# A change to a kernel

A Trainium2 kernel in raw Bass. Each change is traced through the code before it is run; then its result is given, and at the end why.

## The inputs

From the reference program:

~~~python
D_MODEL = 1024
BATCH = 1
SEQ = 256
DEPTH = 2
N_MEM = 256
N_EVEN = (DEPTH + 1) // 2
N_ODD = DEPTH // 2
EPS = 1e-6
ROPE_THETA = 10000.0
GLA_HEADS = 4
GLA_DK = D_MODEL // 16
GLA_DV = D_MODEL // 8
GLA_GATE_RANK = 16
GLA_TAU = 16.0
GLA_CHUNK = 64
SB_HEADS = 8
SB_DH = D_MODEL // 16
SB_Q_BLOCK = 128
MOBA_HEADS = 8
MOBA_DH = D_MODEL // 16
MOBA_BLOCK = 256
MOBA_TOPK = 3
MOBA_Q_BLOCK = 64
RG_WIDTH = D_MODEL // 2
RG_BLOCKS = 8
RG_BDIM = RG_WIDTH // RG_BLOCKS
RG_CONV = 4
RG_C = 8.0
XA_HEADS = 4
XA_DH = D_MODEL // 8
PEER_HEADS = 8
PEER_NKEYS = 128
PEER_N = PEER_NKEYS * PEER_NKEYS
PEER_DQ = D_MODEL // 4
PEER_TOPK = 16
PEER_T_BLOCK = 128
EVEN_WIDTHS = (GLA_HEADS * GLA_DK, GLA_HEADS * GLA_DK, GLA_HEADS * GLA_DV, GLA_HEADS * GLA_DV,
               GLA_GATE_RANK, SB_HEADS * SB_DH, SB_HEADS * SB_DH, SB_HEADS * SB_DH)
EVEN_IN = sum(EVEN_WIDTHS)
EVEN_OUT = GLA_HEADS * GLA_DV + SB_HEADS * SB_DH
ODD_IN = sum(ODD_WIDTHS)
~~~

The reference program's inputs, by name, type and shape:

~~~text
x: float32 [1, 256, 1024]
mem: float32 [1, 256, 1024]
positions: int32 [1, 256]
ev_norm: float32 [1, 1024]
ev_w_in: float32 [1, 1024, 3088]
ev_gla_gate_up: float32 [1, 16, 256]
ev_gla_gate_b: float32 [1, 256]
ev_gla_out_norm: float32 [1, 128]
ev_w_out: float32 [1, 1024, 1024]
od_norm: float32 [1, 1024]
od_w_in: float32 [1, 1024, 2560]
od_q_norm: float32 [1, 64]
od_k_norm: float32 [1, 64]
od_conv_w: float32 [1, 4, 512]
od_conv_b: float32 [1, 512]
od_gate_a_w: float32 [1, 8, 64, 64]
od_gate_a_b: float32 [1, 512]
od_gate_x_w: float32 [1, 8, 64, 64]
od_gate_x_b: float32 [1, 512]
od_lambda: float32 [1, 512]
od_w_out: float32 [1, 1024, 1024]
xa_norm: float32 [2, 1024]
xa_mem_norm: float32 [2, 1024]
xa_wq: float32 [2, 1024, 512]
xa_wkv: float32 [2, 1024, 1024]
xa_q_norm: float32 [2, 128]
xa_k_norm: float32 [2, 128]
xa_wo: float32 [2, 512, 1024]
ffn_norm: float32 [2, 1024]
peer_wq: float32 [2, 1024, 2048]
peer_subkeys: float32 [2, 8, 2, 128, 128]
peer_u: float32 [2, 16384, 1024]
peer_v: float32 [2, 16384, 1024]
~~~

## The kernel

This version passes the check below. Parts that the changes do not touch are left out, as marked.

~~~python
import math
from contextlib import ExitStack
import concourse.bass as bass
import numpy as np
from concourse import mybir
D = 1024
T = 256
M = 256
P = 128
KC = D // P
TT = T // P
LAYERS = 2
BANKS = 8
BANK = 512
EPS = 1e-6
LN_SET = 5
EXP_LN_SET = 6
GLA_H, GLA_DK, GLA_DV, GLA_RANK, GLA_TAU = 4, 64, 128, 16, 16.0
GLA_CHUNK = 64
SB_H, SB_D = 8, 64
MO_H, MO_D = 8, 64
RG_W, RG_CONV, RG_C = 512, 4, 8.0
RG_B = 64
XA_H, XA_D = 4, 128
PE_H, PE_K, PE_KEYS, PE_DQ = 8, 16, 128, 128
EXPERTS = PE_KEYS * PE_KEYS
PAIRS = PE_H * PE_K
EV = dict(gq=0, gk=256, gv=512, gr=1024, gg=1536, sq=1552, sk=2064, sv=2576)
OD = dict(mq=0, mk=512, mv=1024, rx=1536, rg=2048)
RING = 4
BLOCK = 4096
VECS = {}
# ... lines 33 to 39 left out
NVEC = sum(n for _, n in VECS.values())
LEVELS = [P >> i for i in range(8)]
CONSTS = {}
# ... lines 43 to 46 left out
NCONST = sum(n for _, n in CONSTS.values())
G = 8
TURNS = T // G
RECTS = ((0, 1, 16, 0), (1, 3, 8, 16), (4, 4, 4, 40), (8, 8, 1, 56))
CANDS = 64
LATE_EXP = 4
LATE_FLIP = 6
LATE_IN = 8
def constants():
    c = np.zeros((P, NCONST), np.float32)
    def put(name, a):
        at, n = CONSTS[name]
        c[:, at:at + n] = np.asarray(a, np.float32).reshape(P, n)
# ... lines 60 to 77 left out
def picks():
    p, f = np.arange(3 * G)[:, None], np.arange(G * P)[None, :]
    return (p // 3 == f // P).astype(np.dtype("bfloat16"))
def weight_blocks(d):
    def cols(w, at, n=512):
        return w[:, at:at + n].rearrange("(k p) n -> p k n", p=P)
    out = []
    def keys(l):
        out.append((f"xk{l}", cols(d[f"xa_wkv{l}"], 0), f"xk{l}.1"))
    def rest(l):
        out.append((f"xv{l}", cols(d[f"xa_wkv{l}"], 512), f"xv{l}.1"))
        out.append((f"xq{l}", cols(d[f"xa_wq{l}"], 0), f"xq{l}.1"))
        out.append((f"xo{l}", cols(d[f"xa_wo{l}"], 0, 1024), f"xo{l}.3"))
        for b in range(4):
            out.append((f"pq{l}{b}", cols(d[f"peer_wq{l}"], 512 * b), f"pq{l}.{2 * b + 1}"))
            if b == 0:
                out.append((f"sub{l}", d["subkeys"][l], f"ps{l}.7"))
    out.append(("ev_qk", cols(d["ev_w_in"], EV["gq"]), "gk"))
    out.append(("ev_gv", cols(d["ev_w_in"], EV["gv"]), "gv1"))
    for n in ("sq", "sk", "sv", "gr"):
        out.append((f"ev_{n}", cols(d["ev_w_in"], EV[n]), f"{n}1"))
    keys(0)
    out += [(f"ev_out{b}", cols(d["ev_w_out"], 512 * b), f"ev_out{2 * b + 1}") for b in range(2)]
    rest(0)
    for n, last in (("mq", "mqk1"), ("mk", "mqk3"), ("rx", "rx1"), ("mv", "mv1"), ("rg", "rg1")):
        out.append((f"od_{n}", cols(d["od_w_in"], OD[n]), last))
    keys(1)
    out += [(f"od_out{b}", cols(d["od_w_out"], 512 * b), f"od_out{2 * b + 1}") for b in range(2)]
    rest(1)
    return out
XA_LAG, SB_LAG, MO_LAG = 2, 2, 2
LEVEL_FILL = ["sq0", "sq1", "sk0", "sk1", "sv0", "sv1", "gr0", "gr1"]
KEY_STEPS = (1, 3, 5, 7)
def psum_jobs():
    jobs = []
    def attention(score, flip, mix, heads, per_mix, lag, fill):
        for h in range(heads + lag + 1):
            if h < heads:
                jobs.append(f"{score}{h}")
            if 0 <= h - lag < heads:
                jobs.append(f"{flip}{h - lag}")
            if h - lag - 1 >= 0 and (h - lag - 1) % per_mix == 0:
                jobs.append(f"{mix}{(h - lag - 1) // per_mix}")
            jobs.extend(fill.get(h, []))
    def projection(name, norm, after):
        jobs.extend([f"{name}0", f"{name}1", f"norm_{norm}", f"{name}2", f"{name}3"] + after)
    def cross(l):
        jobs.extend(f"xq{l}.{i}" for i in range(2))
        jobs.append(f"xv{l}.1")
        jobs.extend(f"xqn{l}.{i}" for i in range(2))
        attention(f"xs{l}.", f"xt{l}.", f"xm{l}.", XA_H, 1, XA_LAG, {})
        projection(f"xo{l}.", f"ffn{l}", [])
    def peer(l):
        for g in range(4):
            jobs.extend([f"pq{l}.{2 * g}", f"pq{l}.{2 * g + 1}", f"xr{l}.{g}", f"ps{l}.{g}", f"ps{l}.{4 + g}"])
        jobs.append(f"pt{l}")
    jobs.extend(["norm_ev", "gq", "gk", "gg", "gate", "gv0", "gv1", "norm_mem"])
    for i in range(len(LEVELS) + 1):
        jobs.extend([f"lev{i}.0", f"lev{i}.1"])
        jobs.extend(LEVEL_FILL[i:i + 1])
    jobs.extend(["glao0", "glao1"])
    attention("sbz", "sbr", "sbo", SB_H, 2, SB_LAG, {KEY_STEPS[0]: ["glan0", "glan1", "xk0.0"], KEY_STEPS[2]: ["xk0.1"]})
    jobs.extend(["xkn0.0", "xkn0.1"])
    projection("ev_out", "xa0", ["xv0.0"])
    cross(0)
    peer(0)
    jobs.append("norm_od")
    jobs.extend(f"mqk{i}" for i in range(4))
    jobs.append("rx0")
    jobs.extend(f"mqkn{i}" for i in range(4))
    jobs.extend(["rx1", "mv0"])
    jobs.extend(f"rot{i}" for i in range(4))
    jobs.extend(["mv1", "rg0", "rg1"])
    jobs.extend(f"rgate{i}" for i in range(4))
    attention("ms", "mt", "mm", MO_H, 2, MO_LAG, {KEY_STEPS[0]: ["xk1.0"], KEY_STEPS[2]: ["xk1.1"]})
    jobs.extend(["xkn1.0", "xkn1.1"])
    projection("od_out", "xa1", ["xv1.0"])
    cross(1)
    peer(1)
    return {name: n for n, name in enumerate(jobs)}
def trunk(nc, d, out_d):
    F, I32, U32, BF = mybir.dt.float32, mybir.dt.int32, mybir.dt.uint32, mybir.dt.bfloat16
    ACT, ALU, AX = mybir.ActivationFunctionType, mybir.AluOpType, mybir.AxisListType
    X = AX.X
    JOB = psum_jobs()
    BLOCKS = weight_blocks(d)
    AT = {name: b for b, (name, _, _) in enumerate(BLOCKS)}
    with ExitStack() as ctx:
        def sb(name, shape, dt=F):
            return ctx.enter_context(nc.sbuf_tensor(name, shape, dt))
        def sem(name):
            return ctx.enter_context(nc.semaphore(name))
        xT = sb("xT", [P, KC, T])
        hT = sb("hT", [P, KC, T])
# ... lines 172 to 198 left out
        def const(name):
            at, n = CONSTS[name]
            return cst[:, at:at + n]
        def vec(name):
            at, n = VECS[name]
            return vecs[:, at:at + n]
        ident, ones, head_ones = const("ident"), const("ones"), const("head_ones")
# ... lines 206 to 272 left out
        x_parts = arena[:, 12288:15360].bitcast(BF).rearrange("p (t c d) -> p t c d", c=3, d=D)
        row_turn = hT[0:3 * G, 4:KC, :].rearrange("p c t -> p (c t)").bitcast(BF).rearrange("p (i d) -> p i d", d=D)
        y_turn = hT[0:G, 0:4, :].rearrange("p c t -> p (c t)")
        x_rest = arena[:, 10240:12288].rearrange("p (n d) -> p n d", d=BANK)
        psum = ctx.enter_context(nc.psum_tensor("psum", [P, BANKS, BANK], F))
# ... lines 278 to 324 left out
        x_hi, x_mid, x_lo = sem("x_hi"), sem("x_mid"), sem("x_lo")
        x_less = sem("x_less")
        late_flipped = sem("late_flipped")
        late_in = sem("late_in")
        x_stored = sem("x_stored")
# ... lines 330 to 333 left out
        spread = sem("spread")
# ... lines 335 to 340 left out
        block = ctx.enter_context(nc.Block())
        def full(eng, name):
            n = JOB[name]
            eng.wait_ge(psum_full[n % BANKS], n // BANKS + 1)
            return psum[:, n % BANKS, :]
        def bank_free(name):
            return psum_free[JOB[name] % BANKS]
        def copied(eng, *names):
            for name in names:
                n = JOB[name]
                eng.wait_ge(psum_free[n % BANKS], n // BANKS + 1)
        def parts(name, n):
            return [f"{name}{i}" for i in range(n)]
        def pairs(ap, n=T):
            return ap[:, 0:2 * n].rearrange("p (a t) -> p a t", t=n)
        def stat(h):
            return 64 + 8 * (h % 4)
        NORM = {n: i + 1 for i, n in enumerate(["ev", "mem", "xa0", "ffn0", "od", "xa1", "ffn1"])}
        H = {n: i + 1 for i, n in enumerate(["ev", "xa0", "ffn0", "od", "xa1", "ffn1"])}
        HEAD = {"x0": 0, "m": XA_H, "x1": XA_H + MO_H}
        x_dram = nc.dram_tensor("x_parts", (LAYERS, T * 3, D), BF, kind="Internal").ap()
        def turns(engine, turn, stops=(), done=0):
            if done == 0:
                turn(0, 0)
            for stop, between in (*stops, (TURNS - 2, None)):
                with engine.Fori(done // 2, stop // 2) as n:
                    turn(2 * n + 1, 1)
                    turn(2 * n + 2, 0)
                if between:
                    between()
                done = stop
            turn(TURNS - 1, 1)
        @block.sync
        def _(sp):
            sp.dma_start(xT[:], d["xT"]).then_inc(in_x, 16)
            at, _ = CONSTS["levels"]
            sp.dma_start(cst[:, 0:at], d["consts"][:, 0:at]).then_inc(in_small, 16)
            sp.dma_start(vecs[:], d["vecs"]).then_inc(in_small, 16)
            sp.dma_start(w_gg[:], d["ev_w_in"][:, EV["gg"]:EV["gg"] + GLA_RANK]
                         .rearrange("(k p) n -> p k n", p=P)).then_inc(in_small, 16)
            sp.dma_start(gate_up[:], d["gate_up"]).then_inc(in_small, 16)
            def load(b):
                _, src, _ = BLOCKS[b]
                if b >= RING:
                    full(sp, BLOCKS[b - RING][2])
                dst = ring[:, b % RING, :]
                if len(src.shape) == 3:
                    dst = dst.rearrange("p (k n) -> p k n", n=src.shape[2])
                else:
                    dst = dst[:, 0:src.shape[1]]
                sp.dma_start(dst, src).then_inc(w_loaded[b % RING], 16)
            load(0)
            load(1)
            sp.dma_start(cst[:, at:NCONST], d["consts"][:, at:NCONST]).then_inc(in_mem, 16)
            load(2)
            sp.dma_start(memT[:], d["memT"]).then_inc(in_mem, 16)
            load(3)
            sp.dma_start(w_rg[:], d["rg_gates"]).then_inc(in_mem, 16)
            sp.dma_start(sinT[:].bitcast(I32), d["positions"].to_broadcast([P, T])).then_inc(in_mem, 16)
            sp.dma_start(pick[:], d["pick"]).then_inc(in_mem, 16)
            nxt = RING
            for l in range(LAYERS):
                last = min(AT[f"sub{l}"] + 2 * RING, len(BLOCKS))
                for b in range(nxt, last):
                    load(b)
                nxt = last
                sp.wait_ge(x_lo, 4 * (l + 1))
                for t in range(TT):
                    sp.dma_start(x_dram[l, 3 * P * t:3 * P * (t + 1), :].rearrange("(p c) d -> p c d", c=3),
                                 x_parts[:, t]).then_inc(x_stored, 16)
                sp.wait_ge(x_stored, 32 * (l + 1))
                def fetch(i, odd):
                    if not (isinstance(i, int) and i < 2):
                        sp.wait_ge(spread, G * i + (l * T - G))
                    sp.dma_start(row_turn[:, odd, :], x_dram[l, bass.ds(i * 3 * G, 3 * G), :]).then_inc(row_in[odd], 16)
                turns(sp, fetch)
            sp.wait_ge(added, LAYERS * TURNS + 1)
            sp.dma_start(out_d, xT[:]).then_inc(stored, 16)
            sp.wait_ge(stored, 16)
        @block.tensor
        def _(pe):
            seen = [0]
            def job(name):
                n = JOB[name]
                assert n == seen[0], (name, n, seen[0])
                seen[0] += 1
                if n >= BANKS:
                    pe.wait_ge(psum_free[n % BANKS], n // BANKS)
                return psum[:, n % BANKS, :], psum_full[n % BANKS]
            def weights(name, shape3=None):
                b = AT[name]
                pe.wait_ge(w_loaded[b % RING], 16 * (b // RING + 1))
                n = shape3 or 512
                return ring[:, b % RING, :].rearrange("p (k n) -> p k n", n=n)
            def mm(out, lhsT, rhs, start=True, stop=True):
                return nc.tensor.matmul(out, lhsT, rhs, start=start, stop=stop)
            def tile(o, j, w, col, rhs, nk=KC, norm=None):
                for k in range(nk):
                    if norm:
                        pe.wait_ge(h_ready, KC * (H[norm] - 1) + k + 1)
                    last = mm(o[:, j * T:(j + 1) * T], w[:, k, col:col + P], rhs[:, k, :], k == 0, k == nk - 1)
                return last
            def features(name, w, col, rhs, nk=KC, norm=None):
                o, done = job(name)
                tile(o, 0, w, col, rhs, nk, norm)
                tile(o, 1, w, col + P, rhs, nk).then_inc(done, 1)
            def rows(name, w, lhs, tile):
                o, done = job(name)
                for k in range(KC):
                    last = mm(o, lhs[:, k, tile * P:(tile + 1) * P], w[:, k, :], k == 0, k == KC - 1)
                last.then_inc(done, 1)
            def sums(o, name, quarters):
                for q in quarters:
                    pe.wait_ge(squared, 4 * (NORM[name] - 1) + q + 1)
                    for c in (2 * q, 2 * q + 1):
                        last = mm(o[:, 0:T], ones, sqb[:, c * T:(c + 1) * T], c == 0, c == KC - 1)
                return last
            def norm(name):
                o, done = job(f"norm_{name}")
                sums(o, name, range(4)).then_inc(done, 1)
            key_bank = {}
            def key_tile(l, n):
                if n == 0:
                    pe.wait_ge(mem_ready, 2 * l + 1)
                if n % 2 == 0:
                    key_bank["o"] = job(f"xk{l}.{n // 2}")
                o, done = key_bank["o"]
                last = tile(o, n % 2, weights(f"xk{l}"), n * P, hT)
                if n % 2:
                    last.then_inc(done, 1)
            def key_norms(l):
                for i in range(2):
                    pe.wait_ge(k_sq, 4 * l + i + 1)
                    o, done = job(f"xkn{l}.{i}")
                    mm(o, ones, key_tmp[l][:, 0, i * 512:(i + 1) * 512]).then_inc(done, 1)
            def attention(score, flip, mix, heads, lag, fill):
                for h in range(heads + lag + 1):
                    if h < heads:
                        score(h)
                    if 0 <= h - lag < heads:
                        flip(h - lag)
                    if h - lag - 1 >= 0:
                        mix(h - lag - 1)
                    if h in fill:
                        fill[h]()
            def projection(name, block_names, src, nk, norm_name, after):
                per = 4 // len(block_names)
                for i in range(4):
                    w = weights(block_names[i // per], 2 * P * per)
                    features(f"{name}{i}", w, 2 * P * (i % per), src, nk)
                    if i == 1:
                        o, done = job(f"norm_{norm_name}")
                    if i >= 2:
                        sums(o, norm_name, [i - 2])
                sums(o, norm_name, [2])
                after()
                sums(o, norm_name, [3]).then_inc(done, 1)
            def cross(l):
# ... lines 499 to 507 left out
                def score(h):
                    if h == 0:
                        pe.wait_ge(k_norm, 4 * l + 4)
                    o, done = job(f"xs{l}.{h}")
                    for q in range(TT):
                        last = mm(o[:, q * M:(q + 1) * M], xqT[:, h, q * P:(q + 1) * P], knT[:, h, :])
                    last.then_inc(done, 1)
                def flip(h):
                    pe.wait_ge(probs_norm, at + h + 1)
                    o, done = job(f"xt{l}.{h}")
                    for m in range(2):
                        for q in range(TT):
                            last = nc.tensor.transpose(o[:, m * T + q * P:m * T + (q + 1) * P],
                                                       xp[:, h % 4, q, m * P:(m + 1) * P], ident)
                    last.then_inc(done, 1)
                def mix(h):
                    copied(pe, f"xt{l}.{h}")
                    if h == 0:
                        copied(pe, f"xv{l}.0", f"xv{l}.1")
                    o, done = job(f"xm{l}.{h}")
                    for m in range(2):
                        last = mm(o[:, 0:T], vM[:, m, h * P:(h + 1) * P], xpt[:, h % 4, m, :], m == 0, m == 1)
                    last.then_inc(done, 1)
                attention(score, flip, mix, XA_H, XA_LAG, {})
                copied(pe, *parts(f"xm{l}.", XA_H))
                projection(f"xo{l}.", [f"xo{l}"], oT, XA_H, f"ffn{l}", lambda: None)
            def mixer_out(kind, l):
                def values():
                    pe.wait_ge(mem_ready, 2 * l + 2)
                    rows(f"xv{l}.0", weights(f"xv{l}"), mhV, 0)
                projection(f"{kind}_out", [f"{kind}_out0", f"{kind}_out1"], mixT, KC, f"xa{l}", values)
            def peer(l):
                b = AT[f"sub{l}"]
                sub = ring[:, b % RING, 0:16 * PE_KEYS].rearrange("p (c n) -> p c n", n=PE_KEYS)
                for g in range(4):
                    w = weights(f"pq{l}{g}")
                    for i in range(2):
                        features(f"pq{l}.{2 * g + i}", w, 2 * P * i, hT, norm=f"ffn{l}" if g == i == 0 else None)
                    o, done = job(f"xr{l}.{g}")
                    for c in range(4):
                        last = nc.tensor.transpose(o[:, c * P:(c + 1) * P],
                                                   hT[:, 4 * (g % 2) + c, (g // 2) * P:(g // 2 + 1) * P], ident)
                    last.then_inc(done, 1)
                    copied(pe, f"pq{l}.{2 * g}", f"pq{l}.{2 * g + 1}")
                    if g == 0:
                        pe.wait_ge(w_loaded[b % RING], 16 * (b // RING + 1))
                    for t in range(TT):
                        o, done = job(f"ps{l}.{4 * t + g}")
                        for c in range(4):
                            last = mm(o[:, c * P:(c + 1) * P], qpT[:, 4 * g + c, t * P:(t + 1) * P],
                                      sub[:, 4 * g + c, :])
                        last.then_inc(done, 1)
                pe.wait_ge(routed, 2 * l + 1)
                o, done = job(f"pt{l}")
                nc.tensor.transpose(o[:, 0:P], eidx, ident)
                nc.tensor.transpose(o[:, P:2 * P], gates, ident).then_inc(done, 1)
                copied(pe, *parts(f"ps{l}.", 8), f"pt{l}")
                at, turn_at = l * T, l * TURNS
                def spread_x(i, j, odd):
                    if j == 0:
                        pe.wait_ge(row_in[odd], 8 * (i + (turn_at + 2 - odd)))
                    if j >= 2 or not isinstance(i, int) or i:
                        pe.wait_ge(dotted, G * i + (at + j - 1))
                    for b in range(2):
                        last = mm(xb[j % 2][:, b * BANK:(b + 1) * BANK], pick[:, j * P:(j + 1) * P],
                                  row_turn[:, odd, b * BANK:(b + 1) * BANK])
                    last.then_inc(spread, 1)
                def turn_back(i):
                    pe.wait_ge(turn_out, i + (turn_at + 1))
                    pe.wait_ge(added, i + (turn_at + 1))
                    pe.sem_inc(turn_seen, 1)
                    for c in range(KC):
                        last = nc.tensor.transpose(po[:, c, :], y_turn[:, c * P:(c + 1) * P], ident[0:G, 0:G])
                    last.then_inc(turned, 1)
                def turn(i, odd):
# ... lines 583 to 599 left out
                def flip_late():
                    pe.wait_ge(routed, 2 * l + 2)
                    nc.tensor.transpose(late_bank[:, 0:P], eidx, ident)
                    nc.tensor.transpose(late_bank[:, P:2 * P], gates, ident).then_inc(late_flipped, 1)
                spread_x(0, 0, 0)
                turns(pe, turn, [(LATE_FLIP, flip_late)])
# ... lines 606 to 624 left out
            def level_fill(i):
                name = LEVEL_FILL[i]
                w, half = weights(f"ev_{name[:-1]}"), int(name[-1])
                if name.startswith("sv"):
                    rows(name, w, hT, half)
                else:
                    features(name, w, 256 * half, hT)
# ... lines 632 to 664 left out
            def gla_norms():
                for i in range(2):
                    copied(pe, f"glao{i}")
                    o, done = job(f"glan{i}")
                    mm(o, ones, sqb[:, i * 512:(i + 1) * 512]).then_inc(done, 1)
            def sb_score(h):
                r, a = slice(64 * (h % 2), 64 * (h % 2) + 64), h // 2
                if h == 0:
                    copied(pe, "sq0", "sq1", "sk0", "sk1", "sv0", "sv1")
                o, done = job(f"sbz{h}")
                mm(o[:, 0:T], sqk[r, 4 + a, 0:P], sqk[r, a, :])
                mm(o[:, T:T + P], sqk[r, 4 + a, P:T], sqk[r, a, P:T]).then_inc(done, 1)
            def sb_flip(h):
                r, a = slice(64 * (h % 2), 64 * (h % 2) + 64), h // 2
                pe.wait_ge(sb_rem, h + 1)
                rem = sb_log[:, h % 3, :]
                o, done = job(f"sbr{h}")
                mm(o[:, 0:T], const("tri"), rem[:, 0:T], True, False)
                mm(o[:, P:T], ones, rem[:, T:T + P], False, False)
                mm(o[:, 0:T], sqk[r, 4 + a, 0:P], sqk[r, a, :], False, True)
                mm(o[:, T:T + P], const("tri"), rem[:, T:T + P], True, False)
                mm(o[:, T:T + P], sqk[r, 4 + a, P:T], sqk[r, a, P:T], False, True).then_inc(done, 1)
            mix_bank = {}
            def mix64(jobname, h, v, wt):
                if h % 2 == 0:
                    mix_bank["o"] = job(f"{jobname}{h // 2}")
                o, done = mix_bank["o"]
                r = slice(64 * (h % 2), 64 * (h % 2) + 64)
                mm(o[r, 0:T], v[:, 0, h * 64:(h + 1) * 64], wt[:, 0:T], True, False)
                last = mm(o[r, P:T], v[:, 1, h * 64:(h + 1) * 64], wt[:, T:T + P], False, True)
                return last, done
            def sb_mix(h):
                pe.wait_ge(sb_wt, h + 1)
                last, done = mix64("sbo", h, sv, sb_w[:, h % 3, :])
                if h % 2:
                    last.then_inc(done, 1)
                else:
                    last.then_inc(sb_mixed, 1)
            def key_fill(l, more=None):
                fill = {h: (lambda n=n: key_tile(l, n)) for n, h in enumerate(KEY_STEPS)}
                if more:
                    fill[KEY_STEPS[0]] = lambda: (more(), key_tile(l, 0))
                return fill
# ... lines 708 to 738 left out
            def mo_score(h):
                if h == 0:
                    pe.wait_ge(rot_in, 4)
                    copied(pe, "mv0", "mv1")
                r, a = slice(64 * (h % 2), 64 * (h % 2) + 64), h // 2
                o, done = job(f"ms{h}")
                mm(o[:, 0:P], mqkr[r, a, 0:P], mqkr[r, 4 + a, 0:P])
                mm(o[:, P:3 * P], mqkr[r, a, P:T], mqkr[r, 4 + a, :]).then_inc(done, 1)
            def mo_flip(h):
                pe.wait_ge(probs_norm, HEAD["m"] + h + 1)
                o, done = job(f"mt{h}")
                for i in range(3):
                    last = nc.tensor.transpose(o[:, i * P:(i + 1) * P], mp[:, h % 4, i * P:(i + 1) * P], ident)
                last.then_inc(done, 1)
            def mo_mix(h):
                copied(pe, f"mt{h}")
                last, done = mix64("mm", h, mv, mpt[:, h % 2, :])
                if h % 2:
                    last.then_inc(done, 1)
                else:
                    last.then_inc(mo_mixed, 1)
# ... lines 760 to 768 left out
        def _(act):
            count = [0]
            def link(ins):
                count[0] += 1
                ins.then_inc(act_chain, 1)
                act.wait_ge(act_chain, count[0])
            def fn(out, in_, f, **k):
                return nc.scalar.activation(out, in_, f, **k)
            def load_table(which):
                nc.scalar.add_instruction(mybir.InstLoadActFuncSet(
                    name=nc.get_next_instruction_name(), engine=mybir.EngineType.Activation,
                    act_func_set_id=which, ins=[], outs=[]))
            def copy_out(name, dst, scale=1.0):
                width = 1
                for n in dst.shape[1:]:
                    width *= n
                o = full(act, name)[0:dst.shape[0], 0:width]
                if len(dst.shape) == 3:
                    o = o.rearrange("p (a t) -> p a t", t=dst.shape[2])
                fn(dst, o, ACT.Copy, scale=scale).then_inc(bank_free(name), 1)
            def square(name, src, after=()):
                for q in range(4):
                    if after:
                        copied(act, after[q])
                    fn(sqb[:, 2 * q * T:(2 * q + 2) * T], src[:, 2 * q:2 * q + 2, :].rearrange("p c t -> p (c t)"),
                       ACT.Square).then_inc(squared, 1)
            def norm(name):
                o = full(act, f"norm_{name}")
                fn(rstd[:], o[:, 0:T], ACT.Ln, scale=1.0 / D, bias=EPS).then_inc(bank_free(f"norm_{name}"), 1)
                copied(act, f"norm_{name}")
                fn(rstd[:], rstd[:], ACT.Exp, scale=-0.5).then_inc(rstd_ready, 1)
            def project(names, dsts, scales=None):
                for i, (n, x) in enumerate(zip(names, dsts)):
                    copy_out(n, x, (scales or [1.0] * len(names))[i])
            def head_squares(l, kind, src, tmp):
                copied(act, f"{kind}{l}.0", f"{kind}{l}.1")
                for i in range(2):
                    fn(tmp[:, 0, i * 512:(i + 1) * 512], src[:, 2 * i:2 * i + 2, :].rearrange("p a t -> p (a t)"),
                       ACT.Square).then_inc(k_sq, 1)
            def head_roots(l, kind, tmp):
                r = [tmp[:, 1, i * 512:(i + 1) * 512] for i in range(2)]
                load_table(LN_SET)
                for i in range(2):
                    o = full(act, f"{kind}n{l}.{i}")
                    fn(r[i], o, ACT.Ln, scale=1.0 / XA_D, bias=EPS).then_inc(bank_free(f"{kind}n{l}.{i}"), 1)
                load_table(EXP_LN_SET)
                for i in range(2):
                    copied(act, f"{kind}n{l}.{i}")
                    fn(r[i], r[i], ACT.Exp, scale=-0.5).then_inc(k_rstd, 1)
            def cross(l):
                out = "ev_out" if l == 0 else "od_out"
                square(f"xa{l}", xT, parts(out, 4))
                copy_out(f"xv{l}.0", vM[:, 0, :])
                norm(f"xa{l}")
                project([f"xq{l}.0", f"xq{l}.1"], [xqT[:, 0:2, :], xqT[:, 2:4, :]])
                tmp = sqb[:].rearrange("p (a n) -> p a n", n=1024)
                head_squares(l, "xq", xqT, tmp)
                copy_out(f"xv{l}.1", vM[:, 1, :])
                head_roots(l, "xq", tmp)
                at = HEAD[f"x{l}"]
                def probs_of(h):
                    act.wait_ge(neg_max, at + h + 1)
                    o = full(act, f"xs{l}.{h}")
                    b = stat(h)
                    for q in range(TT):
                        ins = fn(xp[:, h % 4, q, :], o[:, q * M:(q + 1) * M], ACT.Exp, scale=XA_D ** -0.5,
                                 bias=small[:, b + q:b + q + 1], accum_out=small[:, b + 2 + q:b + 3 + q])
                        if q == 0:
                            link(ins)
                    ins.then_inc(bank_free(f"xs{l}.{h}"), 1)
                for h in range(XA_H + XA_LAG + 1):
                    if h < XA_H:
                        probs_of(h)
                    if 0 <= h - XA_LAG < XA_H:
                        copy_out(f"xt{l}.{h - XA_LAG}", xpt[:, (h - XA_LAG) % 4])
                    if h - XA_LAG - 1 >= 0:
                        copy_out(f"xm{l}.{h - XA_LAG - 1}", oT[:, h - XA_LAG - 1, :])
            def peer(l):
                square(f"ffn{l}", xT, parts(f"xo{l}.", 4))
                norm(f"ffn{l}")
                for g in range(4):
                    project([f"pq{l}.{2 * g}", f"pq{l}.{2 * g + 1}"], [qpT[:, 4 * g:4 * g + 2, :], qpT[:, 4 * g + 2:4 * g + 4, :]])
                    fn(x_rest[:, g, :], full(act, f"xr{l}.{g}"), ACT.Copy).then_inc(bank_free(f"xr{l}.{g}"), 1)
                    copy_out(f"ps{l}.{4 + g}", late[:, g * BANK:(g + 1) * BANK])
                def part(n, c):
                    return x_parts[:, n // 2, c, (n % 2) * BANK:(n % 2 + 1) * BANK]
                for n in range(4):
                    copied(act, f"xr{l}.{n}")
                    fn(part(n, 0), x_rest[:, n, :], ACT.Copy).then_inc(x_hi, 1)
                for n in range(4):
                    act.wait_ge(x_less, 4 * l + n + 1)
                    fn(part(n, 1), x_rest[:, n, :], ACT.Copy).then_inc(x_mid, 1)
                def exponentials(t):
                    act.wait_ge(top_ready, TT * l + t + 1)
                    fn(top, top, ACT.Exp).then_inc(top_exp, 1)
                exponentials(0)
                copied(act, f"pt{l}")
                at, turn_at = l * T, l * TURNS
                def turn(i, odd):
                    for j in range(G):
                        act.wait_ge(dotted, G * i + (at + j + 1))
                        fn(gelus[:, j:j + 1], dots[:, j:j + 1], ACT.Gelu).then_inc(gelu_done, 1)
                        act.wait_ge(gelu_done, G * i + (at + j + 1))
                        act.wait_ge(expert_mm, G * i + (at + j + 1))
                        fn(wts[:, j, j:j + 1], gelus[:, j:j + 1], ACT.Copy,
                           scale=gateT[:, bass.ds(G * i + j, 1)]).then_inc(weighed, 1)
                    act.wait_ge(expert_mm, G * i + (at + 2 * G))
                    if not (isinstance(i, int) and i == 0):
                        act.wait_ge(turned, i + turn_at)
                    fn(y_turn, acc, ACT.Copy).then_inc(turn_out, 1)
                turns(act, turn, [(LATE_EXP, lambda: exponentials(1)),
                                  (LATE_IN + 2, lambda: act.wait_ge(late_in, l + 1))])
            load_table(EXP_LN_SET)
# ... lines 882 to 884 left out
            project(["gq", "gk"], [gqk[:, 0:2, :], gqk[:, 2:4, :]], [GLA_DK ** -0.5, 1.0])
            copy_out("gg", ggT[0:GLA_RANK, :])
            copied(act, "gate")
            link(fn(gl, gy, ACT.Abs))
# ... lines 889 to 911 left out
            for i in range(2):
                o = full(act, f"glao{i}")
                link(fn(go[:, 2 * i:2 * i + 2, :], pairs(o), ACT.Copy))
                fn(sqb[:, i * 512:(i + 1) * 512], o, ACT.Square).then_inc(bank_free(f"glao{i}"), 1)
            def gla_roots():
                for i in range(2):
                    o = full(act, f"glan{i}")
                    r = sqb[:, 1024 + i * 512:1024 + (i + 1) * 512]
                    fn(r, o, ACT.Ln, scale=1.0 / GLA_DV, bias=EPS).then_inc(bank_free(f"glan{i}"), 1)
                    copied(act, f"glan{i}")
                    fn(r, r, ACT.Exp, scale=-0.5).then_inc(gla_gate, 1)
            def sb_soften(h):
                o = full(act, f"sbz{h}")[:, 0:3 * P]
                if h >= 3:
                    act.wait_ge(sb_rem, h - 2)
                a = sb_abs[:, h % 3, :]
                link(fn(a, o, ACT.Abs))
                link(fn(a, a, ACT.Exp, scale=-1.0))
                fn(a, a, ACT.Ln, bias=1.0).then_inc(sb_soft, 1)
            def sb_weigh(h):
                o = full(act, f"sbr{h}")[:, 0:3 * P]
                if h >= 3 and (h - 3) % 2 == 0:
                    act.wait_ge(sb_mixed, (h - 3) // 2 + 1)
                fn(sb_w[:, h % 3, :], o, ACT.Exp).then_inc(bank_free(f"sbr{h}"), 1)
            def key_copy(l, h):
                if h == KEY_STEPS[1]:
                    copy_out(f"xk{l}.0", knT[:, 0:2, :])
                if h == KEY_STEPS[3]:
                    copy_out(f"xk{l}.1", knT[:, 2:4, :])
# ... lines 941 to 969 left out
            for i in range(4):
                o = full(act, f"mqkn{i}")
                r = sqb[:, i * 512:(i + 1) * 512]
                fn(r, o, ACT.Ln, scale=1.0 / MO_D, bias=EPS).then_inc(bank_free(f"mqkn{i}"), 1)
                copied(act, f"mqkn{i}")
                fn(r, r, ACT.Exp, scale=-0.5).then_inc(mo_rstd, 1)
            project(["rx1", "mv0", "mv1"], [rxT[:, 2:4, :], mv[:, 0, :], mv[:, 1, :]])
            for i in range(2):
                o = full(act, f"rg{i}")
                fn(rgT[:, 2 * i:2 * i + 2, :], pairs(o), ACT.Gelu_apprx_tanh).then_inc(bank_free(f"rg{i}"), 1)
            act.wait_ge(lam_b, 1)
            for c in range(4):
                o = full(act, f"rgate{c}")
                for j in range(2):
                    ins = fn(gax[:, c, j, :], o[:, j * T:(j + 1) * T], ACT.Tanh, scale=0.5,
                             bias=small[:, 24 + 4 * j + c:25 + 4 * j + c])
                    if j == 0:
                        link(ins)
                ins.then_inc(bank_free(f"rgate{c}"), 1)
            def mo_probs(h):
                act.wait_ge(neg_max, HEAD["m"] + h + 1)
                s = ms_sb[:, h % 2, :]
                b = stat(h)
                link(fn(mp[:, h % 4, 0:P], s[:, 0:P], ACT.Exp, scale=MO_D ** -0.5, bias=small[:, b:b + 1],
                        accum_out=small[:, b + 2:b + 3]))
                fn(mp[:, h % 4, P:3 * P], s[:, P:3 * P], ACT.Exp, scale=MO_D ** -0.5,
                   bias=small[:, b + 1:b + 2], accum_out=small[:, b + 3:b + 4]).then_inc(probs, 1)
            def mo_flipped(h):
                if h >= 2 and h % 2 == 0:
                    act.wait_ge(mo_mixed, h // 2)
                copy_out(f"mt{h}", mpt[:, h % 2, :])
# ... lines 1001 to 1020 left out
        def _(dve):
            V = nc.vector
            count = [0]
            def step(ins):
                count[0] += 1
                ins.then_inc(dve_chain, 1)
            def settle():
                dve.wait_ge(dve_chain, count[0])
            def link(ins):
                step(ins)
                settle()
            def norm(name, src, gain, dst, ready):
                dve.wait_ge(rstd_ready, NORM[name])
                if name == "mem":
                    link(V.tensor_tensor(dst, src, rstd[:].rearrange("p (a t) -> p a t", a=1).to_broadcast([P, KC, T]), ALU.mult))
                    return
                for c in range(KC):
                    V.scalar_tensor_tensor(dst[:, c, :], src[:, c, :], gain[:, c:c + 1], rstd[:], ALU.mult, ALU.mult)\
                        .then_inc(ready, 1)
            def residual(names):
                for i, name in enumerate(names):
                    o = full(dve, name)
                    x2 = xT[:, 2 * i:2 * i + 2, :]
                    V.tensor_tensor(x2, x2, pairs(o), ALU.add).then_inc(bank_free(name), 1)
            def memory(l, mh):
                g = vec(f"xa_mem_norm{l}")
                for c in range(KC):
                    ins = V.tensor_scalar(mh[:, c, :], memT[:, c, :], g[:, c:c + 1], None, ALU.mult)
                    if c < KC - 1:
                        step(ins)
                ins.then_inc(mem_ready, 1)
            def head_norm(l, kind, x_, tmp):
                base = 4 * l + (0 if kind == "xk" else 2)
                g = vec(f"xa_{kind[1]}_norm{l}")
                for i in range(2):
                    dve.wait_ge(k_rstd, base + i + 1)
                    v = x_[:, 2 * i:2 * i + 2, :].rearrange("p a t -> p (a t)")
                    V.scalar_tensor_tensor(v, v, g, tmp[:, 1, i * 512:(i + 1) * 512],
                                           ALU.mult, ALU.mult).then_inc(k_norm, 1)
# ... lines 1060 to 1063 left out
                def maxima(h):
                    o = full(dve, f"xs{l}.{h}")
                    b = stat(h)
                    link(V.tensor_reduce(small[:, b + 4:b + 6], pairs(o, M), X, ALU.max))
                    V.tensor_scalar(small[:, b:b + 2], small[:, b + 4:b + 6], -(XA_D ** -0.5), None, ALU.mult)\
                        .then_inc(neg_max, 1)
                def divide(h):
                    copied(dve, f"xs{l}.{h}")
                    b = stat(h)
                    link(V.reciprocal(small[:, b + 2:b + 4], small[:, b + 2:b + 4]))
                    for q in range(TT):
                        ins = V.tensor_scalar(xp[:, h % 4, q, :], xp[:, h % 4, q, :], small[:, b + 2 + q:b + 3 + q],
                                              None, ALU.mult)
                        if q == 0:
                            step(ins)
                    ins.then_inc(probs_norm, 1)
# ... lines 1080 to 1085 left out
            def peer(l):
                norm(f"ffn{l}", xT, vec(f"ffn_norm{l}"), hT, h_ready)
                NEG = -3.0e38
                def best_keys(t, first, n):
# ... lines 1090 to 1095 left out
                    def src(h):
                        return o[:, h % 4 * P:(h % 4 + 1) * P]
# ... lines 1098 to 1105 left out
                    if t == 0:
                        ins.then_inc(bank_free(name), 1)
                        copied(dve, name)
                    settle()
# ... lines 1110 to 1183 left out
                def softmax(t):
                    dve.wait_ge(top_exp, TT * l + t + 1)
                    link(V.tensor_reduce(small[:, 48:56], top, X, ALU.add))
                    link(V.reciprocal(small[:, 56:64], small[:, 48:56]))
                    V.tensor_tensor(gates.rearrange("p (h k) -> p h k", k=PE_K), top,
                                    small[:, 56:64].rearrange("p (h o) -> p h o", o=1).to_broadcast([P, PE_H, PE_K]), ALU.mult)\
                        .then_inc(routed, 1)
# ... lines 1191 to 1211 left out
                step(V.tensor_copy(idxT[:, 0:P], o[:, 0:P]))
                V.tensor_copy(gateT[:, 0:P], o[:, P:2 * P]).then_inc(bank_free(f"pt{l}"), 1)
                at, turn_at = l * T, l * TURNS
                def add_turn(i):
                    dve.wait_ge(turned, i + (turn_at + 1))
                    xs = xT[:, :, bass.ds(i * G, G)]
                    V.tensor_tensor(xs, xs, po, ALU.add).then_inc(added, 1)
                def turn(i, odd):
                    for j in range(G):
                        dve.wait_ge(gathered[j], 16 * i + 16 * (turn_at + 1))
                        dve.wait_ge(spread, G * i + (at + j + 1))
                        V.tensor_tensor_reduce(out=slot[j][:, 0:D], in0=slot[j][:, 0:D], in1=xb[j % 2], scale=1.0, scalar=0.0,
                                               op0=ALU.mult, op1=ALU.add, accum_out=dots[:, j:j + 1]).then_inc(dotted, 1)
                        dve.wait_ge(dotted, G * i + (at + j + 1))
                        if j == 3 and not (isinstance(i, int) and i == 0):
                            add_turn(i - 1)
                        if isinstance(i, int) and i < LATE_IN and j % 2:
                            route_late((G * i + j) // 2)
# ... lines 1230 to 1247 left out
            def rotary_angles():
# ... lines 1249 to 1262 left out
                link(V.scalar_tensor_tensor(ang, tmp, -2 * math.pi, ang, ALU.mult, ALU.add))
                V.tensor_scalar(ang, ang, 3.1415925, -3.1415925, ALU.min, ALU.max).then_inc(tables, 1)
            o = full(dve, "gate")
            step(V.tensor_scalar(gy[:, 0, :], o[:, 0:T], vec("gate_b")[:, 0:1], None, ALU.add))
            V.tensor_scalar(gy[:, 1, :], o[:, T:2 * T], vec("gate_b")[:, 1:2], None, ALU.add)\
                .then_inc(bank_free("gate"), 1)
            dve.wait_ge(gate_log, 1)
            link(V.scalar_tensor_tensor(gl, gy, 0.0, gl, ALU.min, ALU.subtract))
# ... lines 1271 to 1280 left out
            def level_operands(li, m):
                dve.wait_ge(decay_ready, 2 * li + 2)
                dve.wait_ge(dist_ready, len(LEVELS))
                if li == 0:
                    copied(dve, "gk")
# ... lines 1286 to 1297 left out
            def level_scores(li):
                for par in range(2):
# ... lines 1300 to 1302 left out
                    else:
# ... lines 1304 to 1306 left out
                        ins = V.copy_predicated(attn[:, par].rearrange("p a t q -> p (a t) q"), msk,
                                                o.rearrange("p (n q) -> p n q", q=P))
                    ins.then_inc(bank_free(f"lev{li}.{par}"), 1)
                    copied(dve, f"lev{li}.{par}")
            for li, m in enumerate(LEVELS):
# ... lines 1312 to 1317 left out
            def sb_remain(h):
                o = full(dve, f"sbz{h}")[:, 0:3 * P]
                dve.wait_ge(sb_soft, h + 1)
                a, r = sb_abs[:, h % 3, :], sb_log[:, h % 3, :]
                if h >= 3:
                    n = JOB[f"sbr{h - 3}"]
                    dve.wait_ge(psum_full[n % BANKS], n // BANKS + 1)
                V.scalar_tensor_tensor(a, o, 0.0, a, ALU.max, ALU.add).then_inc(bank_free(f"sbz{h}"), 1)
                copied(dve, f"sbz{h}")
                V.scalar_tensor_tensor(r, a, -1.0, const("past"), ALU.mult, ALU.mult).then_inc(sb_rem, 1)
            def sb_mask(h):
                copied(dve, f"sbr{h}")
                w_ = sb_w[:, h % 3, :]
                V.scalar_tensor_tensor(w_, w_, 1.0, const("past"), ALU.min, ALU.mult).then_inc(sb_wt, 1)
            copied(dve, "gr1")
            memory(0, hT)
# ... lines 1334 to 1368 left out
            for i in range(4):
# ... lines 1370 to 1372 left out
                r = mqkr[:, 2 * i:2 * i + 2, :]
                V.tensor_tensor(r, pairs(o), sn, ALU.mult).then_inc(bank_free(f"rot{i}"), 1)
                copied(dve, f"rot{i}")
                dve.wait_ge(qk_in, 4)
# ... lines 1377 to 1390 left out
            def mo_max(h):
                o = full(dve, f"ms{h}")
                b, s = stat(h), ms_sb[:, h % 2, :]
                if h >= 2:
                    dve.wait_ge(probs, h - 1)
                V.tensor_tensor(s, o[:, 0:3 * P], const("causal"), ALU.add).then_inc(bank_free(f"ms{h}"), 1)
                copied(dve, f"ms{h}")
                step(V.tensor_reduce(small[:, b + 4:b + 5], s[:, 0:P], X, ALU.max))
                link(V.tensor_reduce(small[:, b + 5:b + 6], s[:, P:3 * P], X, ALU.max))
                V.tensor_scalar(small[:, b:b + 2], small[:, b + 4:b + 6], -(MO_D ** -0.5), None, ALU.mult)\
                    .then_inc(neg_max, 1)
            def mo_div(h):
                dve.wait_ge(probs, h + 1)
                b = stat(h)
                link(V.reciprocal(small[:, b + 2:b + 4], small[:, b + 2:b + 4]))
                step(V.tensor_scalar(mp[:, h % 4, 0:P], mp[:, h % 4, 0:P], small[:, b + 2:b + 3], None, ALU.mult))
                V.tensor_scalar(mp[:, h % 4, P:3 * P], mp[:, h % 4, P:3 * P], small[:, b + 3:b + 4], None, ALU.mult)\
                    .then_inc(probs_norm, 1)
# ... lines 1409 to 1447 left out
        def _(pool):
            def take(j, odd):
                nc.gpsimd.indirect_dma_start(slot[j], None, d["experts"],
                                             bass.IndirectOffsetOnAxis(ap=idx_turn[:, odd, j:j + 1], axis=0))\
                    .then_inc(gathered[j], 16)
            for l in range(LAYERS):
                at, turn_at = l * T, l * TURNS
                for n in range(4):
                    pool.wait_ge(x_hi, 4 * l + n + 1)
                    part = x_parts[:, n // 2, :, (n % 2) * BANK:(n % 2 + 1) * BANK]
                    nc.gpsimd.tensor_tensor(x_rest[:, n, :], x_rest[:, n, :], part[:, 0, :], ALU.subtract).then_inc(x_less, 1)
                for n in range(4):
                    pool.wait_ge(x_mid, 4 * l + n + 1)
                    part = x_parts[:, n // 2, :, (n % 2) * BANK:(n % 2 + 1) * BANK]
                    nc.gpsimd.tensor_tensor(part[:, 2, :], x_rest[:, n, :], part[:, 1, :], ALU.subtract).then_inc(x_lo, 1)
                copied(pool, f"pt{l}")
                pool.wait_ge(x_stored, 32 * (l + 1))
# ... lines 1465 to 1469 left out
                def turn(i, odd):
                    for j in range(G):
                        pool.wait_ge(expert_mm, G * i + (at + j + 1))
                        pool.sem_inc(slot_taken, 1)
                        take(j, odd)
                def next_indices(i, odd):
                    for j in range(G):
                        pool.wait_ge(gathered[j], 16 * i + 16 * turn_at)
                    nc.gpsimd.tensor_copy(idx_turn[:, odd, :], idxT[:, bass.ds(i * G + G, G)]).then_inc(turn_idx, 1)
                    pool.wait_ge(turn_idx, i + (turn_at + 2))
                def turn_and_next(i, odd):
                    turn(i, odd)
                    next_indices(i, 1 - odd)
# ... lines 1483 to 1490 left out
def kernel(**inputs):
# ... lines 1492 to 1494 left out
    def columns(v, n=P):
        return np.ascontiguousarray(v.reshape(-1, n).T)
    def transposed(x):
        return np.ascontiguousarray(x.T.reshape(-1, P, x.shape[0]).transpose(1, 0, 2))
    vecs = np.zeros((P, NVEC), np.float32)
    def put(name, v):
        at, n = VECS[name]
        vecs[:, at:at + n] = v
# ... lines 1503 to 1525 left out
    sub = a["peer_subkeys"].reshape(LAYERS, 16, PE_KEYS, PE_DQ).transpose(0, 3, 1, 2)
# ... lines 1527 to 1540 left out
    d = {n: nc.dram_tensor(f"in_{n}", x.shape, mybir.dt.from_np(x.dtype), kind="ExternalInput").ap()
         for n, x in arrays.items()}
    out_d = nc.dram_tensor("out_0", (P, KC, T), mybir.dt.float32, kind="ExternalOutput").ap()
# ... lines 1544 to 1548 left out
~~~

## The check

Each version is built for the chip and then run in the instruction-level simulator with its race detector on. The run must end, and the outputs must be finite and agree with the reference within bounds. A version can fail by a data race, a semaphore race, a deadlock, NaN or inf, wrong values, a read of memory that it has not written, or a refusal by the build. The simulator fills memory that was never written with NaN and refuses most reads of bytes that still belong to an earlier tile.

## Change 1, to the kernel above

~~~diff
--- before.py
+++ after.py
@@ -107,6 +107,7 @@
     return out
 XA_LAG, SB_LAG, MO_LAG = 2, 2, 2
 LEVEL_FILL = ["sq0", "sq1", "sk0", "sk1", "sv0", "sv1", "gr0", "gr1"]
+X_ROWS = ((0, 1), (2, 3), (), ())
 KEY_STEPS = (1, 3, 5, 7)
 def psum_jobs():
     jobs = []
@@ -129,7 +130,8 @@
         projection(f"xo{l}.", f"ffn{l}", [])
     def peer(l):
         for g in range(4):
-            jobs.extend([f"pq{l}.{2 * g}", f"pq{l}.{2 * g + 1}", f"xr{l}.{g}", f"ps{l}.{g}", f"ps{l}.{4 + g}"])
+            jobs.extend([f"pq{l}.{2 * g}", f"pq{l}.{2 * g + 1}"] + [f"xr{l}.{n}" for n in X_ROWS[g]])
+            jobs.extend([f"ps{l}.{g}", f"ps{l}.{4 + g}"])
         jobs.append(f"pt{l}")
     jobs.extend(["norm_ev", "gq", "gk", "gg", "gate", "gv0", "gv1", "norm_mem"])
     for i in range(len(LEVELS) + 1):
@@ -400,20 +402,24 @@
             sp.dma_start(pick[:], d["pick"]).then_inc(in_mem, 16)
             nxt = RING
             for l in range(LAYERS):
-                last = min(AT[f"sub{l}"] + 2 * RING, len(BLOCKS))
-                for b in range(nxt, last):
+                after = AT[f"sub{l}"] + RING
+                for b in range(nxt, after):
                     load(b)
-                nxt = last
                 sp.wait_ge(x_lo, 4 * (l + 1))
                 for t in range(TT):
                     sp.dma_start(x_dram[l, 3 * P * t:3 * P * (t + 1), :].rearrange("(p c) d -> p c d", c=3),
                                  x_parts[:, t]).then_inc(x_stored, 16)
+                if after < len(BLOCKS):
+                    load(after)
+                nxt = after + 1
+                full(sp, f"pq{l}.7")
                 sp.wait_ge(x_stored, 32 * (l + 1))
                 def fetch(i, odd):
                     if not (isinstance(i, int) and i < 2):
                         sp.wait_ge(spread, G * i + (l * T - G))
                     sp.dma_start(row_turn[:, odd, :], x_dram[l, bass.ds(i * 3 * G, 3 * G), :]).then_inc(row_in[odd], 16)
                 turns(sp, fetch)
+                sp.wait_ge(spread, T * (l + 1))
             sp.wait_ge(added, LAYERS * TURNS + 1)
             sp.dma_start(out_d, xT[:]).then_inc(stored, 16)
             sp.wait_ge(stored, 16)
@@ -543,11 +549,12 @@
                     w = weights(f"pq{l}{g}")
                     for i in range(2):
                         features(f"pq{l}.{2 * g + i}", w, 2 * P * i, hT, norm=f"ffn{l}" if g == i == 0 else None)
-                    o, done = job(f"xr{l}.{g}")
-                    for c in range(4):
-                        last = nc.tensor.transpose(o[:, c * P:(c + 1) * P],
-                                                   hT[:, 4 * (g % 2) + c, (g // 2) * P:(g // 2 + 1) * P], ident)
-                    last.then_inc(done, 1)
+                    for n in X_ROWS[g]:
+                        o, done = job(f"xr{l}.{n}")
+                        for c in range(4):
+                            last = nc.tensor.transpose(o[:, c * P:(c + 1) * P],
+                                                       hT[:, 4 * (n % 2) + c, (n // 2) * P:(n // 2 + 1) * P], ident)
+                        last.then_inc(done, 1)
                     copied(pe, f"pq{l}.{2 * g}", f"pq{l}.{2 * g + 1}")
                     if g == 0:
                         pe.wait_ge(w_loaded[b % RING], 16 * (b // RING + 1))
@@ -846,18 +853,19 @@
             def peer(l):
                 square(f"ffn{l}", xT, parts(f"xo{l}.", 4))
                 norm(f"ffn{l}")
+                def part(n, c):
+                    return x_parts[:, n // 2, c, (n % 2) * BANK:(n % 2 + 1) * BANK]
                 for g in range(4):
                     project([f"pq{l}.{2 * g}", f"pq{l}.{2 * g + 1}"], [qpT[:, 4 * g:4 * g + 2, :], qpT[:, 4 * g + 2:4 * g + 4, :]])
-                    fn(x_rest[:, g, :], full(act, f"xr{l}.{g}"), ACT.Copy).then_inc(bank_free(f"xr{l}.{g}"), 1)
+                    for n in X_ROWS[g]:
+                        copy_out(f"xr{l}.{n}", x_rest[:, n, :])
                     copy_out(f"ps{l}.{4 + g}", late[:, g * BANK:(g + 1) * BANK])
-                def part(n, c):
-                    return x_parts[:, n // 2, c, (n % 2) * BANK:(n % 2 + 1) * BANK]
-                for n in range(4):
-                    copied(act, f"xr{l}.{n}")
-                    fn(part(n, 0), x_rest[:, n, :], ACT.Copy).then_inc(x_hi, 1)
-                for n in range(4):
-                    act.wait_ge(x_less, 4 * l + n + 1)
-                    fn(part(n, 1), x_rest[:, n, :], ACT.Copy).then_inc(x_mid, 1)
+                    for n in X_ROWS[g]:
+                        copied(act, f"xr{l}.{n}")
+                        fn(part(n, 0), x_rest[:, n, :], ACT.Copy).then_inc(x_hi, 1)
+                    for n in X_ROWS[g - 1]:
+                        act.wait_ge(x_less, 4 * l + n + 1)
+                        fn(part(n, 1), x_rest[:, n, :], ACT.Copy).then_inc(x_mid, 1)
                 def exponentials(t):
                     act.wait_ge(top_ready, TT * l + t + 1)
                     fn(top, top, ACT.Exp).then_inc(top_exp, 1)
~~~

### Trace

1. The diff, in order.
 - `X_ROWS = ((0, 1), (2, 3), (), ())` is a new constant.
 - `psum_jobs.peer`: two `xr` jobs after the queries of g=0 and of g=1, none later. Bank numbers shift inside the peer.
 - SP: weight loads stop at `AT[sub]+RING`; stores to `x_dram` come next, then one `load(after)`, `full(sp, pq{l}.7)`, the turns, and `wait_ge(spread, T*(l+1))`. Touches `ring`, `w_loaded`, `x_lo`, `x_stored`, `row_turn` (in `hT`).
 - PE: `xr` transposes loop over `X_ROWS[g]`, indexed by n.
 - ACT: the `x_hi` and `x_mid` passes move into the g loop. Touches `x_rest`, `x_parts`.

2. Job order on all engines. New offsets within one peer: pq0 0, pq1 1, xr0 2, xr1 3, ps0 4, ps4 5; pq2 6, pq3 7, xr2 8, xr3 9, ps1 10, ps5 11; pq4 12, pq5 13, ps2 14, ps6 15; pq6 16, pq7 17, ps3 18, ps7 19, pt 20. That is 21 jobs, as before (4·5+1), so jobs outside this region keep their numbers and banks. PE issues pq pair, `for n in X_ROWS[g]`, then `ps{l}.{4*t+g}` for t=0,1: g=0 gives ps0, ps4. This matches the list, so the `assert n == seen[0]` holds at every trip.

3. Do the transposes still build the right rows? The old g served as chunk index: `4*(g%2)+c`, token block `g//2`. The new text uses n in the same places. n=0,1 take tokens 0-127, chunks 0-3 and 4-7; n=2,3 take tokens 128-255. `part(n, c)` uses `n//2` and `n%2` likewise. Values are unchanged. `copy_out` computes width 512 for `x_rest[:, n, :]` and increments the same `bank_free`; ACT may read PSUM and write SBUF.

4. Can bank reuse form a cycle? Job 8 (xr2) waits for job 0, copied by ACT; job 9 for pq1; 10 and 11 for xr0, xr1, copied by ACT before ps4; 12 (pq4) for ps0, freed by DVE; 13 for ps4, copied by ACT at the end of g=0; 16, 17 for xr2, xr3; 18 for ps1 by DVE; 19 for ps5 by ACT; 20 for pq4. At g=0 ACT consumes pq0, pq1, xr0, xr1, ps4, all issued by PE with no need of anything ACT does later. DVE's printed part of `best_keys` needs ps banks; some of its lines are left out. No printed cycle.

5. Could ACT stall on the pool inside the loop? g=0: hi 0,1 raise `x_hi` to 2 (l=0); `X_ROWS[-1]` is the last entry, `()`, so no mid. g=1: xr2, xr3, ps5, hi 2,3 raise it to 4, then mid 0,1 wait `x_less` 1 and 2. g=2: mid 2,3 wait `x_less` 3 and 4. g=3: `X_ROWS[2]` is empty. The pool raises `x_less` n+1 after `x_hi` n+1, so by g=1 it can already give 2, and by g=2 all four. Its second loop needs `x_mid` 1..4, all given by g=2. In layer 1 the thresholds are 5..8 and the order is the same. Every increment comes from one engine in ascending n, so a count names one piece.

6. Are the data hazards on `x_rest` and `x_parts` ordered? hi reads `x_rest` after `copied(act, xr n)`, an increment carried by the copy itself. The pool overwrites `x_rest[n]` after `x_hi` n+1, so after hi's read. mid reads after `x_less`. The pool's final subtraction waits `x_mid`. The pool's final subtraction is ordered after its first one by the chain `x_less`, ACT's mid, `x_mid`. The stores wait `x_lo` 4(l+1); all four pieces are then complete.

7. `x_parts` is now written from g=0 on, while `qpT` is being read by ps matmuls. Formerly the first hi followed ACT's copy of ps7, so every `qpT` read had ended. Does `x_parts` (arena columns 12288 to 15359) share bytes with `qpT` or `late`? The arena's other views are in left-out lines. `x_rest` just below (10240 to 12287) was already written from g=0, showing only that its own columns are free. The printed code does not decide this point; it remains the main risk. Attention operands that might live there are finished: hi at g=0 follows pq and xr results, which PE completes after `xo` and its norm sums.

8. Previous-layer use of those bytes: gathers and expert work of layer 0 precede layer 1's cross. ACT already wrote `x_rest` at layer 1's g=0, and the new write is behind the same PE results. Layer 0's stores from `x_parts` finished before SP fetched any row, by `x_stored` 32.

9. SP's loads. Let s = AT[sub]; s-1 is pq0, s+1..s+3 pq1..pq3. The first loop loads through s+3, whose wait is `full` of pq0's last job `pq{l}.1`; s+2 waits for `xo`'s last. So no weights needed by peer are behind the `x_lo` wait. After `x_lo`, for l=0, `load(s+4)` waits `ps0.7`, the last reader of the subkeys in that slot. `nxt = s+5`, so od_mk and its followers load after the turns; PE needs them only after its own turns. For l=1, s+4 equals `len(BLOCKS)`, since `rest(1)` ends with pq3, and the `if` skips the load. No block is skipped or loaded twice.

10. Removed ordering: `x_lo` used to arrive after ACT had copied ps7, which implied PE's last read of `hT`. Now it can arrive while PE is still reading `hT` for pq6, pq7. May `fetch(0)` then overwrite `hT[0:24, 4:6]`? The added `full(sp, f"pq{l}.7")` stands before the fetches. The last matmul of pq7 carries that increment, and per the Trainium skill's TensorE page matmuls complete in program order; all xr transposes are earlier. The stores issued before it do not touch `hT`. Closed in both layers, and `x_stored` still precedes the row reads from DRAM.

11. `sp.wait_ge(spread, T*(l+1))` is 256 then 512. `spread_x` adds one per token; DVE already waits up to G·31+at+8 = 256(l+1). The value is reached, and SP owes no further fetch at that point: `turns` ends with `turn(31, 1)`. The final `added` wait is unchanged.

12. PSUM handover to the turns: PE still waits `copied` for all eight ps and pt. The pq7 copy is waited for in g=3; the xr banks are released earlier on ACT's queue than ps7's copy, which PE waits for. The lines that give `xb` and `po` their banks and most of PE's `turn` are left out, but the banks' last users pq5..pt are all covered by these waits.

13. Weighing: counts, bank cycles, row indices and weight loads all agree. The riskiest removed order, row fetches over `hT`, is closed by `full(sp, f"pq{l}.7")`. The remaining doubt is an unseen arena alias of `x_parts` with `qpT`, which would be a data race. The forecast is a pass.

Verdict before the run: it passes the check (chance of passing: 80 in 100).

### Result

The version passed the check.

## Why change 1 passed

A near version failed with a data race:

~~~text
RaceCondition: Single-core race (core 0)
WRITE(hT) without proper synchronization with prior op READ(hT) which is PE instruction #2645, but this WRITE is only synchronized with PE instructions through #2616. The current op is SDMA packets on HWDGE queue of SP (qSPDynamicHW) engines 0,1,2,3,4,5,6,7,8,9,10,11 (#79 on engine 0).
Prior Instruction I-2558 :  PE Matmult out=[dt.float32@psum_set+1792:[[4096, 128], [1, 256]]] in=[dt.float32@hT_set+1024:[[2048, 128], [1, 256]], dt.float32@ring_set+2432:[[16384, 128], [1, 128]]] start_tensor_calc=False stop_tensor_calc=False tile_size=(128, 128) tile_position=(0, 0) 
[cut]
~~~

From that version to this one:

~~~diff
--- before.py
+++ after.py
@@ -413,4 +413,5 @@
                     load(after)
                 nxt = after + 1
+                full(sp, f"pq{l}.7")
                 sp.wait_ge(x_stored, 32 * (l + 1))
                 def fetch(i, odd):
~~~

The place most easily broken is the row fetch into `hT[0:3 * G, 4:KC, :]`. SP's gate before it, `x_lo`, now comes from pieces finished by g=2, while PE may still read `hT` for `pq{l}.6` and `pq{l}.7`. Before the change the first `x_hi` followed ACT's copy of `ps{l}.7`, which covered those reads.

The added `full(sp, f"pq{l}.7")` restores the order: that increment rides on the last query matmul, and the Trainium skill's TensorE page has matmuls complete in program order.

The near version lacks only this line. Its message names an SP DMA write of `hT` against a PE read that is not waited for. The printed operand fits `pq{l}.7`: `hT_set+1024` is chunk 4, `ring_set+2432` is 4·512+384 in slot 0, and `psum_set+1792` is the second half of bank 3.

Likely layer 1, by the code: in layer 0 `load(after)` waits for `ps0.7` and already covers the read. In layer 1 `AT[sub1]+RING` is 33, equal to `len(BLOCKS)`, so that load and its wait are skipped. The message does not name the layer. The ordering rule comes from the message and the code.

On a chip. No chip run of this version is shown, and a pass in the simulator leaves that open.

The trace in hindsight. Step 10 decided it: it found the lost order between `x_lo` and the reads of `hT` for pq6 and pq7, and closed it with the added wait. Step 9 held the detail that, for layer 0, the load waits for `ps0.7` and that layer 1 skips it, but did not join it to step 10. Step 7 rested on left-out arena lines, and which attention operands live there was a guess, though that PE has finished with them follows from its order; the pass shows no race between `x_parts` and `qpT` in the simulator. Steps 4 and 12 also met left-out lines of `best_keys` and `turn`; the run found no deadlock or bank conflict there.

To carry over. When work is moved earlier so that a semaphore rises sooner, list the reads that its old, later value also covered. Check each layer apart, since a conditional load can carry the wait in one and be skipped in the last.
